# Input turn for the projections: second half of x transposed on the Vector engine, with matching permuted rows of w_in

A Trainium2 kernel in raw Bass, reviewed for correctness before it was run.

## The reference

~~~python
import math
import jax
import jax.numpy as jnp
from jax import lax
import numpy as np
D_MODEL = 2048
BATCH = 1
SEQ = 256
DEPTH = 1
CHUNK = 64
MIX_WIDTH = D_MODEL
GLA_HEADS = 4
GLA_DV = MIX_WIDTH // 2 // GLA_HEADS
GLA_DK = GLA_DV // 2
GLA_GATE_RANK = 16
GLA_TAU = 16.0
RET_HEADS = 4
RET_DV = MIX_WIDTH // 2 // RET_HEADS
RET_DK = RET_DV
ROPE_BASE = 10000.0
PEER_HEADS = 8
PEER_NKEYS = 128
PEER_N = PEER_NKEYS * PEER_NKEYS
PEER_QDIM = 256
PEER_TOPK = 16
PEER_TOKEN_BLOCK = 128
LN_EPS = 1e-5
DEEPNORM_ALPHA = (2 * DEPTH) ** 0.25
DEEPNORM_BETA = (8 * DEPTH) ** -0.25
PROJ_SIZES = (GLA_HEADS * GLA_DK, GLA_HEADS * GLA_DK, GLA_HEADS * GLA_DV, GLA_HEADS * GLA_DV, GLA_GATE_RANK,
              RET_HEADS * RET_DK, RET_HEADS * RET_DK, RET_HEADS * RET_DV, RET_HEADS * RET_DV)
PROJ_COLS = sum(PROJ_SIZES)
VALUE_SLOTS = (2, 7)
kernel_name = "hybrid_gla_retention_peer_block"
def _layer_norm(x, g, b):
    xf = x.astype(jnp.float32)
    mu = jnp.mean(xf, -1, keepdims=True)
    var = jnp.mean(jnp.square(xf - mu), -1, keepdims=True)
    return ((xf - mu) * lax.rsqrt(var + LN_EPS) * g + b).astype(x.dtype)
def _head_norm(o, gain, center):
    of = o.astype(jnp.float32)
    if center:
        of = of - jnp.mean(of, -1, keepdims=True)
    y = of * lax.rsqrt(jnp.mean(jnp.square(of), -1, keepdims=True) + LN_EPS)
    return y.reshape(o.shape[0], o.shape[1], -1) * gain
def _to_chunks(t):
    b, s, h, d = t.shape
    return t.reshape(b, s // CHUNK, CHUNK, h, d).transpose(1, 0, 3, 2, 4)
def _from_chunks(t):
    nc, b, h, c, d = t.shape
    return t.transpose(1, 0, 3, 2, 4).reshape(b, nc * c, h, d)
def _scan_states(decay, u):
    def step(s, inp):
        d_i, u_i = inp
        return d_i * s + u_i, s
    _, s_prev = lax.scan(step, jnp.zeros(u.shape[1:], u.dtype), (decay, u))
    return s_prev
def _rotary(t, pos):
    half = t.shape[-1] // 2
    inv = ROPE_BASE ** (-jnp.arange(half, dtype=jnp.float32) / half)
    ang = pos.astype(jnp.float32)[:, None] * inv[None, :]
    cos = jnp.cos(ang)[None, :, None, :]
    sin = jnp.sin(ang)[None, :, None, :]
    t1, t2 = t[..., :half], t[..., half:]
    return jnp.concatenate([t1 * cos - t2 * sin, t1 * sin + t2 * cos], -1).astype(t.dtype)
def _gla_chunk_causal(q, k, v, log_a):
    dk = q.shape[-1]
    qc = _to_chunks(q * dk ** -0.5)
    kc = _to_chunks(k)
    vc = _to_chunks(v)
    bc = jnp.cumsum(_to_chunks(log_a), axis=3)
    b_last = bc[:, :, :, -1:, :]
    u = jnp.einsum('nbhcd,nbhce->nbhde', kc * jnp.exp(b_last - bc), vc).astype(jnp.float32)
    s_prev = _scan_states(jnp.exp(b_last[:, :, :, 0, :])[..., None], u)
    o_inter = jnp.einsum('nbhcd,nbhde->nbhce', qc * jnp.exp(bc), s_prev)
    def intra(args):
        q_i, k_i, v_i, b_i = args
        dec = jnp.exp(-jnp.abs(b_i[:, :, :, None, :] - b_i[:, :, None, :, :]))
        a = jnp.einsum('bhnd,bhmd,bhnmd->bhnm', q_i, k_i, dec)
        return jnp.einsum('bhnm,bhme->bhne', a, v_i)
    o_intra = lax.map(intra, (qc, kc, vc, bc))
    return _from_chunks(o_inter + o_intra)
def _retention_chunk_causal(q, k, v):
    dk = q.shape[-1]
    h = q.shape[2]
    log_gamma = jnp.log(1.0 - 2.0 ** (-5.0 - jnp.arange(h, dtype=jnp.float32)))
    idx = jnp.arange(CHUNK, dtype=jnp.float32)
    qc = _to_chunks(q)
    kc = _to_chunks(k * dk ** -0.5)
    vc = _to_chunks(v)
    k_dec = jnp.exp(log_gamma[:, None] * (CHUNK - 1.0 - idx)[None, :])[None, None, :, :, None]
    q_dec = jnp.exp(log_gamma[:, None] * (idx + 1.0)[None, :])[None, None, :, :, None]
    d_intra = jnp.exp(log_gamma[:, None, None] * jnp.abs(idx[:, None] - idx[None, :]))
    u = jnp.einsum('nbhcd,nbhce->nbhde', kc * k_dec, vc).astype(jnp.float32)
    nc = qc.shape[0]
    chunk_decay = jnp.broadcast_to(jnp.exp(log_gamma * CHUNK)[None, None, :, None, None], (nc, 1, h, 1, 1))
    s_prev = _scan_states(chunk_decay, u)
    o_inter = jnp.einsum('nbhcd,nbhde->nbhce', qc, s_prev) * q_dec
    a = jnp.einsum('nbhcd,nbhmd->nbhcm', qc, kc) * d_intra
    o_intra = jnp.einsum('nbhcm,nbhme->nbhce', a, vc)
    return _from_chunks(o_inter + o_intra)
def _hybrid_mixer(h, w_in, w_gate_up, b_gate, gla_g, ret_g, w_out):
    b, s, _ = h.shape
    proj = jnp.einsum('bsd,dn->bsn', h, w_in)
    splits = np.cumsum(PROJ_SIZES)[:-1].tolist()
    gq, gk, gv, gr, glr, rq, rk, rv, rr = jnp.split(proj, splits, axis=-1)
    log_a = jax.nn.log_sigmoid((glr @ w_gate_up + b_gate).astype(jnp.float32)) / GLA_TAU
    o_gla = _gla_chunk_causal(gq.reshape(b, s, GLA_HEADS, GLA_DK), gk.reshape(b, s, GLA_HEADS, GLA_DK),
                              gv.reshape(b, s, GLA_HEADS, GLA_DV), log_a.reshape(b, s, GLA_HEADS, GLA_DK))
    o_gla = _head_norm(o_gla, gla_g, False) * jax.nn.silu(gr)
    pos = jnp.arange(s)
    o_ret = _retention_chunk_causal(_rotary(rq.reshape(b, s, RET_HEADS, RET_DK), pos),
                                    _rotary(rk.reshape(b, s, RET_HEADS, RET_DK), pos),
                                    rv.reshape(b, s, RET_HEADS, RET_DV))
    o_ret = _head_norm(o_ret, ret_g, True) * jax.nn.silu(rr)
    out = jnp.concatenate([o_gla, o_ret], axis=-1) @ w_out
    return out.astype(h.dtype)
def _peer(h, w_q, subkeys, u_tab, v_tab):
    b, s, d = h.shape
    t = b * s
    tb = PEER_TOKEN_BLOCK
    xt = h.reshape(t, d)
    q = (xt @ w_q).reshape(t, PEER_HEADS, 2, PEER_QDIM // 2)
    scores = jnp.einsum('thpd,hpkd->thpk', q, subkeys).astype(jnp.float32)
    vals, idx = lax.top_k(scores, PEER_TOPK)
    cand_s = (vals[:, :, 0, :, None] + vals[:, :, 1, None, :]).reshape(t, PEER_HEADS, -1)
    cand_i = (idx[:, :, 0, :, None] * PEER_NKEYS + idx[:, :, 1, None, :]).reshape(t, PEER_HEADS, -1)
    top_s, sel = lax.top_k(cand_s, PEER_TOPK)
    experts = jnp.take_along_axis(cand_i, sel, axis=-1).reshape(t // tb, tb, -1)
    gates = jax.nn.softmax(top_s, axis=-1).reshape(t // tb, tb, -1)
    def block(args):
        xb, eb, gb = args
        act = jax.nn.gelu(jnp.einsum('tkd,td->tk', u_tab[eb], xb).astype(jnp.float32), approximate=False)
        return jnp.einsum('tk,tkd->td', (gb * act).astype(xb.dtype), v_tab[eb])
    out = lax.map(block, (xt.reshape(t // tb, tb, d), experts, gates))
    return out.reshape(b, s, d).astype(h.dtype)
def setup_inputs(seed: int = 0) -> dict:
    key = jax.random.key(seed)
    ks = jax.random.split(key, 16)
    f32 = jnp.float32
    def nrm(k, shape, scale):
        return jax.random.normal(k, shape, f32) * scale
    col_scale = jnp.concatenate([jnp.full((n,), DEEPNORM_BETA if i in VALUE_SLOTS else 1.0, f32)
                                 for i, n in enumerate(PROJ_SIZES)])
    return {
        "x": nrm(ks[0], (BATCH, SEQ, D_MODEL), 1.0),
        "w_in": nrm(ks[1], (DEPTH, D_MODEL, PROJ_COLS), D_MODEL ** -0.5) * col_scale,
        "w_gla_gate_up": nrm(ks[2], (DEPTH, GLA_GATE_RANK, GLA_HEADS * GLA_DK), GLA_GATE_RANK ** -0.5),
        "b_gla_gate": nrm(ks[3], (DEPTH, GLA_HEADS * GLA_DK), 0.1),
        "gla_norm_g": 1.0 + nrm(ks[4], (DEPTH, GLA_HEADS * GLA_DV), 0.02),
        "ret_norm_g": 1.0 + nrm(ks[5], (DEPTH, RET_HEADS * RET_DV), 0.02),
        "w_out": nrm(ks[6], (DEPTH, MIX_WIDTH, D_MODEL), MIX_WIDTH ** -0.5 * DEEPNORM_BETA),
        "ln1_g": 1.0 + nrm(ks[7], (DEPTH, D_MODEL), 0.02),
        "ln1_b": nrm(ks[8], (DEPTH, D_MODEL), 0.02),
        "w_peer_q": nrm(ks[9], (DEPTH, D_MODEL, PEER_HEADS * PEER_QDIM), D_MODEL ** -0.5),
        "peer_subkeys": nrm(ks[10], (DEPTH, PEER_HEADS, 2, PEER_NKEYS, PEER_QDIM // 2), (PEER_QDIM // 2) ** -0.5),
        "peer_u": nrm(ks[11], (DEPTH, PEER_N, D_MODEL), D_MODEL ** -0.5),
        "peer_v": nrm(ks[12], (DEPTH, PEER_N, D_MODEL), DEEPNORM_BETA),
        "ln2_g": 1.0 + nrm(ks[13], (DEPTH, D_MODEL), 0.02),
        "ln2_b": nrm(ks[14], (DEPTH, D_MODEL), 0.02),
    }
def reference(x, w_in, w_gla_gate_up, b_gla_gate, gla_norm_g, ret_norm_g, w_out, ln1_g, ln1_b,
              w_peer_q, peer_subkeys, peer_u, peer_v, ln2_g, ln2_b):
    h = x
    for l in range(DEPTH):
        mix = _hybrid_mixer(h, w_in[l], w_gla_gate_up[l], b_gla_gate[l], gla_norm_g[l], ret_norm_g[l], w_out[l])
        h = _layer_norm(DEEPNORM_ALPHA * h + mix, ln1_g[l], ln1_b[l])
        ffn = _peer(h, w_peer_q[l], peer_subkeys[l], peer_u[l], peer_v[l])
        h = _layer_norm(DEEPNORM_ALPHA * h + ffn, ln2_g[l], ln2_b[l])
    return h
_drawn_inputs = setup_inputs
def setup_inputs(seed=0):
    import zlib
    import numpy as np
    out = dict(_drawn_inputs(seed))
    spreads = {}
    factors = {'gla_norm_g': 3.24, 'ret_norm_g': 3.302, 'ln2_g': 2.781, 'ln2_b': 2.788}
    for name, (base, spread) in spreads.items():
        noise = np.random.default_rng([zlib.crc32(name.encode()), seed]).standard_normal(out[name].shape)
        drawn = base * np.exp(spread * noise) if base else spread * noise
        out[name] = jnp.asarray(drawn.astype(out[name].dtype))
    for name, factor in factors.items():
        out[name] = (out[name] * factor).astype(out[name].dtype)
    return out
~~~

## The kernel before

This version passed the check below.

Parts that the change does not touch are left out, as marked.

~~~python
import numpy as np
from contextlib import ExitStack
import concourse.bass as bass
from concourse import mybir
F32 = mybir.dt.float32
F32R = mybir.dt.float32r
U32 = mybir.dt.uint32
ALU = mybir.AluOpType
ACT = mybir.ActivationFunctionType
AX = mybir.AxisListType
P = 128
T, D = 256, 2048
TT, KT = T // P, D // P
CH = 64
NCH = T // CH
GH, GDK, GDV = 4, 128, 256
RH, RDK, RDV = 4, 256, 256
RANK = 16
PH, NK, TOPK = 8, 128, 16
COL = 512
EPS = 1e-5
ALPHA = 2 ** 0.25
LOW = -3.0e38
GQ, GV, GLR = 0, 1024, 3072
RQ, RV = GLR + RANK, GLR + RANK + 2048
U_PICK, U_TURN, U_SPREAD = 25, 51, 64
FAR = 768
S_CHUNK, S_FIRST = (5, 4), 2
S_PAIR = sum(S_CHUNK)
S_SLOTS = S_CHUNK[0]
S_PAIRS = P // S_PAIR
LN2_TURN = P // 4 - 1
LAST_DVE = 320
LAST_POOL = (D - 2 * COL - LAST_DVE) // 2
UR = 6
U_UNROLL = 72
U_TWO = 48
A_END, V_END, B_END, O_END, Q_END = 6, 10, 14, 18, 22
STEPS = 8
VRING = 8
LEAD = 3
RING, HI_RING = 8, 4
LEVELS = 6
LOG_GAMMA = np.log(1.0 - 2.0 ** (-5.0 - np.arange(RH, dtype=np.float32))).astype(np.float32)
KEEP = {"ident": P, "iota": P}
MIX = {"cos": T, "sin": T, "scan": T, "masks": (LEVELS + 1) * P, "decay": 3 * RH * P}
def constants():
    c = {}
    c["ident"] = np.eye(P, dtype=np.float32)
    c["iota"] = np.broadcast_to(np.arange(P, dtype=np.float32), (P, P))
    half = RDK // 2
    inv = np.float32(10000.0) ** (-np.arange(half, dtype=np.float32) / np.float32(half))
    ang = np.arange(T, dtype=np.float32)[None, :] * inv.astype(np.float32)[:, None]
    c["cos"], c["sin"] = np.cos(ang), np.sin(ang)
# ... lines 55 to 67 left out
def build(nc, x, w_in, w_up, b_gate, gla_g, ret_g, w_out, ln1_g, ln1_b, w_q, subkeys, peer_u, peer_v,
          ln2_g, ln2_b, keep_c, mix_c, out):
    ctx = ExitStack()
    with ctx:
        sem = lambda name: ctx.enter_context(nc.semaphore(name))
        base = -(-nc.sbuf_base // 64) * 64
        K = 1024
        def at(name, off, shape, dt=F32):
            return nc.alloc_sbuf_tensor_at(name, shape, dt, offset=base + off)
        BIG, HT, WRK, CST = 0, 128 * K, 160 * K, 200 * K
        act_w = at("act_w", BIG, [P, 2, T // 4, P // 2, 4])
        xT = at("xT", HT, [P, 2, KT, T], F32R)
        xT_hi, xT_lo = xT[:, 0], xT[:, 1]
        raw = at("raw", BIG, [P, RING, 2 * COL])
        w_lo = at("w_lo", BIG, [P, RING, 2 * COL], F32R)
        w_hi = at("w_hi", BIG + 32 * K, [P, HI_RING, 2 * COL], F32R)
        proj_v = at("proj_v", BIG + 64 * K, [P, TT, 4 * COL])
        proj_n = at("proj_n", BIG + 96 * K, [P, 24, T])
        mixc = at("mixc", WRK, [P, sum(MIX.values())])
        x_sb = at("x_sb", WRK + 13 * K, [P, TT, D])
        o_sb = at("o_sb", WRK + 13 * K, [P, TT, D])
        gains = at("gains", BIG + 96 * K, [P, D])
        glr_raw = at("glr_raw", BIG + 80 * K, [P, KT, P])
        glr_both = at("glr_both", BIG + 64 * K, [P, KT, P], F32R)
        glr_x = at("glr_x", CST, [P, T])
        wup = at("wup", WRK + 37 * K, [P, GH * GDK])
        small = at("small", CST + 6656, [P, 200])
        keepc = at("keepc", CST + 1536, [P, sum(KEEP.values())])
        b_cum, lvl_e, k_out, a_gla = (at(n, BIG + (48 + 4 * i) * K, [P, 4, T]) for i, n in enumerate(("b_cum", "lvl_e", "k_out", "a_gla")))
        lvl_q, lvl_k = at("lvl_q", BIG + 120 * K, [P, 4, T]), at("lvl_k", BIG + 124 * K, [P, 4, T])
        q_in = at("q_in", WRK + 29 * K, [P, 4, T])
        a_far = at("a_far", WRK + 33 * K, [P, GH, P])
# ... lines 100 to 134 left out
        HALF = D // 2
# ... lines 136 to 152 left out
        h1_dram = nc.dram_tensor("h1_dram", [T, D], F32, kind="Internal").ap()
        NEAR = P * (P // 2) * P
        act_dram = nc.dram_tensor("act_dram", [2 * NEAR, 1], F32, kind="Internal").ap()
        act_near = act_dram[0:NEAR].rearrange("(j n) o -> j (n o)", j=P)
        act_far = act_dram[NEAR:2 * NEAR].rearrange("(i j t) o -> i j (t o)", j=P, t=P)
        at_dram = nc.dram_tensor("at_dram", [P, 2 * P], U32, kind="Internal").ap()
        gate_dram = nc.dram_tensor("gate_dram", [P, P], F32, kind="Internal").ap()
# ... lines 160 to 177 left out
        LOW_ROW = 32
        STACK = LOW_ROW + RANK
        wup_sb = wup[0:STACK, :]
        glrT = at("glrT", CST + 4608, [P, T])
        ps = ctx.enter_context(nc.psum_tensor("ps", [P, 8, 512], F32))
# ... lines 183 to 189 left out
        def by_four(row):
            return row.rearrange("p (q t) -> p q t", t=4)
        def u_bank(i):
            return bank((0, 1, 7)[i % 3])
        def slot(j, f):
            return (4 * j + f) % UR
        keep_in, mix_in, glrw_in, wup_in = sem("keep_in"), sem("mix_in"), sem("glrw_in"), sem("wup_in")
        wup_zero, glr_half = sem("wup_zero"), sem("glr_half")
        x_in = [sem(f"x_in{i}") for i in range(4)]
        x_half, raw_half, hi_half, lo_half = sem("x_half"), sem("raw_half"), sem("hi_half"), sem("lo_half")
        raw_in = [sem(f"raw_in{i}") for i in range(RING)]
        step_free, hi_done, lo_done, acc_free = sem("step_free"), sem("hi_done"), sem("lo_done"), sem("acc_free")
        tr_done, tr_hi, tr_lo = sem("tr_done"), sem("tr_hi"), sem("tr_lo")
        glrw_hi, glrw_lo, glr_done, glrT_done, logit_done = (sem(n) for n in ("glrw_hi", "glrw_lo", "glr_done", "glrT_done", "logit_done"))
        logsig_act, b_done, decay_act, decay_d, decay_done = (sem(n) for n in ("logsig_act", "b_done", "decay_act", "decay_d", "decay_done"))
        lvl_diff, lvl_exp, lvl_ready, lvl_mm, lvl_acc = (sem(n) for n in ("lvl_diff", "lvl_exp", "lvl_ready", "lvl_mm", "lvl_acc"))
        far_sb, lvl_free, o_mm, o_norm = sem("far_sb"), sem("lvl_free"), sem("o_mm"), sem("o_norm")
        rot_done, rs_mm, ra_done, ro_mm, ro_norm = (sem(n) for n in ("rot_done", "rs_mm", "ra_done", "ro_mm", "ro_norm"))
        sig_done, stat_done, rstd_done, gains_in = (sem(n) for n in ("sig_done", "stat_done", "rstd_done", "gains_in"))
        x2_in, ln1_in, y_half, h1_out, h1_in, h1_made = (sem(n) for n in ("x2_in", "ln1_in", "y_half", "h1_out", "h1_in", "h1_made"))
        ln1_rows_in = sem("ln1_rows_in")
        n_block = sem("n_block")
        busy_rows = sem("busy_rows")
        sk_in, sk_mm, sk_sb, score_mm, score_sb = (sem(n) for n in ("sk_in", "sk_mm", "sk_sb", "score_mm", "score_sb"))
        soft_d, soft_e, ijg_done, ijg_mm, ijg_sb = (sem(n) for n in ("soft_d", "soft_e", "ijg_done", "ijg_mm", "ijg_sb"))
# ... lines 215 to 220 left out
        v_hi_done, m_hi_done, v_lo_done, v_free, sum_done = sem("v_hi_done"), sem("m_hi_done"), sem("v_lo_done"), sem("v_free"), sem("sum_done")
        tok_in, picks_done, picks_out, picks_in, gate_in = (sem(n) for n in ("tok_in", "picks_done", "picks_out", "picks_in", "gate_in"))
        near_out, far_done = sem("near_out"), sem("far_done")
        far_out = [sem(f"far_out{s}") for s in range(2)]
        act_in = [sem(f"act_in{s}") for s in range(2)]
        row_in = [sem(f"row_in{s}") for s in range(S_SLOTS)]
        row_added, far_added = sem("row_added"), sem("far_added")
        last_in, y_done, y_pool, out_done = sem("last_in"), sem("y_done"), sem("y_pool"), sem("out_done")
        v_late, late_hi, late_lo, bank_read, gain_ps, shift_ps, shift_done, n_done = (sem(n) for n in ("v_late", "late_hi", "late_lo", "bank_read", "gain_ps", "shift_ps", "shift_done", "n_done"))
        ln_stat, ln_rstd = sem("ln_stat"), sem("ln_rstd")
        win = w_in[0]
        w_rows = lambda w, k: w[2 * k * P:2 * (k + 1) * P, :].rearrange("(k p) n -> p k n", p=P)
        wq_rows = w_q[0].rearrange("(q f l) n -> q l f n", q=4, f=KT)
        u_rows = peer_u[0].rearrange("(i b l) (q d) -> i q l b d", b=4, l=32, q=4)
        v_rows = peer_v[0].rearrange("(i j) d -> i j d", j=P)
        def raw_count(g):
            return 16 * (g + 1) if not isinstance(g, int) or g < O_END else 16 * O_END + 64 * (g + 1 - O_END)
        def used(g, k=STEPS - 1):
            return RING + STEPS * g + k + 1
        def freed(g):
            return g + 1 if g < A_END - 2 else g + 1 - (A_END - 2)
        block = ctx.enter_context(nc.Block())
        @block.sync
        def _(sp):
            def load_step(g, k, w, col):
                sp.wait_ge(step_free, STEPS * g + k + 1)
                sp.dma_start(raw[:, k, :].rearrange("p (k n) -> p k n", k=2), w_rows(w, k)[:, :, bass.ds(col, COL)]).then_inc(raw_in[k], 16)
            def load(g, w, col):
                for k in range(STEPS):
                    load_step(g, k, w, col)
            sp.sem_inc(step_free, RING)
            x_cols = lambda c0, n: (x_sb[:, :, c0:c0 + n], x[0].rearrange("(a p) d -> p a d", p=P)[:, :, c0:c0 + n])
            sp.dma_start(*x_cols(0, COL // 2)).then_inc(x_half, 16)
            sp.dma_start(raw[:, 0, 0:COL], win[0:P, GQ:GQ + COL]).then_inc(raw_half, 16)
            sp.dma_start(raw[:, 0, COL:2 * COL], win[P:2 * P, GQ:GQ + COL]).then_inc(raw_in[0], 16)
            load_step(0, 1, win, GQ)
            sp.dma_start(*x_cols(COL // 2, COL // 2)).then_inc(x_in[0], 16)
            for b in range(1, 4):
                load_step(0, 2 * b, win, GQ)
                sp.dma_start(*x_cols(b * COL, COL)).then_inc(x_in[b], 16)
                load_step(0, 2 * b + 1, win, GQ)
            sp.dma_start(glr_raw[:], win[:, GLR:GLR + P].rearrange("(k p) n -> p k n", p=P)).then_inc(glrw_in, 16)
            sp.wait_ge(wup_zero, 1)
            sp.dma_start(wup[0:RANK, :], w_up[0]).then_inc(wup_in, 16)
            sp.dma_start(wup[LOW_ROW:STACK, :], w_up[0]).then_inc(wup_in, 16)
            with nc.allow_non_contiguous_dma(reason="512 bias values, one channel a partition"):
                sp.dma_start(bias4, b_gate[0].rearrange("(h p) -> p h", p=P)).then_inc(wup_in, 16)
            with nc.allow_non_contiguous_dma(reason="two constants a token"):
                sp.dma_start(tok[:], keep_c[:, 2 * P:2 * P + 2]).then_inc(tok_in, 16)
            load(1, win, GQ + COL)
            sp.dma_start(mixc[:], mix_c).then_inc(mix_in, 16)
            with sp.Fori(2, A_END) as g:
                load(g, win, RQ + (g - 2) * COL)
            for g in range(A_END, B_END):
                half, first = divmod(g - A_END, 4)
                load(g, win, (GV if first < 2 else RV) + 2 * COL * half + COL * (first % 2))
                if g == V_END + 1:
                    sp.wait_ge(ro_mm, RH)
                    sp.dma_start(x_again[:], x[0].rearrange("(a p) d -> p a d", p=P)).then_inc(x2_in, 16)
                    with nc.allow_non_contiguous_dma(reason="2 x 2048 values, one channel a partition"):
                        for n, w in enumerate((ln1_g, ln1_b)):
                            for q in range(4):
                                sp.dma_start(ln_rows[32 * q:32 * q + 32, n, :], w[0].rearrange("(q f l) -> q l f", q=4, f=KT)[q]).then_inc(ln1_in, 16)
                if g == A_END + 2:
                    sp.wait_ge(lvl_acc, LEVELS)
# ... lines 286 to 290 left out
            for k in range(STEPS):
                load_step(O_END - 1, k, w_out[0], (O_END - 1 - B_END) * COL)
                if k % 2:
                    dst, row, c = (ln1g_sb, ln1_g, half_row(k // 2)) if k < 4 else (ln1b_sb, ln1_b, half_row(k // 2 - 2))
                    sp.dma_start(dst[:, c], row[0:1, c].to_broadcast([P, HALF])).then_inc(ln1_rows_in, 16)
            sp.wait_ge(acc_free, freed(B_END + 1))
            sp.dma_start(sk_raw[:], subkeys[0].rearrange("h s k d -> k (h s) d")).then_inc(sk_in, 16)
            for g in range(O_END, Q_END):
                col = (g - O_END) * COL
                for k in range(STEPS):
                    sp.wait_ge(step_free, STEPS * g + k + 1)
                    for q in range(4):
                        sp.dma_start(raw[32 * q:32 * q + 32, k, :].rearrange("p (k n) -> p k n", k=2),
                                     wq_rows[q][:, 2 * k:2 * k + 2, col:col + COL]).then_inc(raw_in[k], 16)
                if g == O_END + 1:
                    sp.wait_ge(h1_made, TT)
                    sp.dma_start(h1_dram.rearrange("(a p) d -> p a d", p=P), h1_rows[:]).then_inc(h1_out, 16)
            sp.wait_ge(h1_out, 16)
            sp.wait_ge(tr_lo, 24)
            def load_u(i, s):
                for q in range(4):
                    sp.dma_start(u_raw[s][32 * q:32 * q + 32, :].rearrange("p (b d) -> p b d", b=4),
                                 u_rows[bass.ds(i, 1), q].rearrange("i l b d -> l (i b) d")).then_inc(u_in[s], 16)
            load_u(0, 0)
            load_u(1, 1)
# ... lines 316 to 325 left out
            def far_store(n, s):
                sp.wait_ge(far_done, n + 1)
                sp.dma_start(act_far[bass.ds(n, 1)].rearrange("i j t -> (i j) t"), far_act[:, s, :]).then_inc(far_out[s], 16)
            with sp.Fori(U_TWO // 2, P // 4 + 2) as ii:
                for s in range(2):
# ... lines 331 to 338 left out
            def load_v(i, s, freed=None, halves=range(2)):
                for h in halves:
                    if freed is not None:
                        sp.wait_ge(v_free, freed + 2 * s + h + 1)
                    sp.dma_start(v_raw[:, 2 * s + h, :], v_rows[bass.ds(i, 1), :, half_row(h)].rearrange("i j d -> j (i d)")).then_inc(v_in[s], 16)
            def quarters_read(left):
                sp.wait_ge(uparts_free, UR + 4 * P - left)
# ... lines 346 to 376 left out
            for ii in range(P // 4 - 3, P // 4):
                for s in range(4 if ii < P // 4 - 1 else 2):
                    load_v(ii * 4 + s, s, ii * 8)
                if ii == LN2_TURN:
                    sp.wait_ge(far_added, 1)
                    for h in range(2):
                        sp.dma_start(ln2g_sb[:, half_row(h)], ln2_g[0:1, half_row(h)].to_broadcast([P, HALF])).then_inc(last_in, 16)
            def store(a, c0, n, done, count):
                sp.wait_ge(done, count)
                sp.dma_start(out[0, a * P:(a + 1) * P, c0:c0 + n], h1_again[:, a, c0:c0 + n]).then_inc(out_done, 16)
            for b in range(2):
                store(0, b * COL, COL, y_done, b + 1)
            store(0, 2 * COL, COL, y_pool, 1)
            store(0, 3 * COL, COL, y_pool, 2)
            for b in range(2):
                store(1, b * COL, COL, y_done, 3 + b)
            store(1, D - 2 * LAST_POOL, LAST_POOL, y_pool, 3)
            store(1, 2 * COL, LAST_DVE, y_done, 5)
            store(1, D - LAST_POOL, LAST_POOL, y_pool, 4)
            sp.wait_ge(out_done, 16 * (TT * 4 + 1))
        def act_turn(act, use, c):
            act.wait_ge(tr_done, use * 8 + c + 1)
            act.activation(xT_hi[:, 2 * c:2 * c + 2, :].rearrange("p a b -> p (a b)"), bank(4 + c % 4), ACT.Copy).then_inc(tr_hi, 1)
        def act_scaled_turn(act, c):
            act.wait_ge(tr_done, 16 + c + 1)
            for k in range(2):
                z, kt = bank(4 + c % 4)[:, k * T:(k + 1) * T], 2 * c + k
                act.activation(z, z, ACT.Identity, bias=ln_rows[:, 1, kt:kt + 1], scale=ln_rows[:, 0, kt:kt + 1])
            act.drain()
            act.activation(xT_hi[:, 2 * c:2 * c + 2, :].rearrange("p a b -> p (a b)"), bank(4 + c % 4), ACT.Copy).then_inc(tr_hi, 1)
        @block.scalar
        def _(act):
            def hi_steps(g, ks):
                for k in ks:
                    act.wait_ge(raw_in[k], raw_count(g))
                    act.wait_ge(step_free, used(g, k - HI_RING))
                    act.activation(w_hi[:, k % HI_RING, :], raw[:, k, :], ACT.Copy).then_inc(hi_done, 1)
            def evac_n(g, dst, tile):
                act.wait_ge(step_free, used(g))
                act.activation(dst[:, tile:tile + 4, :], bank(2 * (g % 2), 2).rearrange("p (a b) -> p a b", a=4), ACT.Copy).then_inc(acc_free, 1)
            def evac_t(g):
                act.wait_ge(step_free, used(g))
                act.activation(proj_v[:, :, (g - A_END) * COL:(g - A_END + 1) * COL], ps[:, 2 * (g % 2):2 * (g % 2) + 2, :], ACT.Copy).then_inc(acc_free, 1)
            def gate(g):
                act.wait_ge(step_free, used(g))
                if g > V_END:
                    act.wait_ge(acc_free, freed(g + 1))
                act.activation(sig[:], ps[:, 2 * (g % 2):2 * (g % 2) + 2, :], ACT.Sigmoid).then_inc(sig_done, 1)
            def level_exp(l):
# ... lines 426 to 430 left out
                act.activation(lvl_x, lvl_e[:].rearrange("p h t -> p (h t)"), ACT.Exp, scale=-1.0).then_inc(lvl_exp, 1)
            def later_turns(g, use, lead=LEAD):
                for k in range(4, STEPS):
                    hi_steps(g, (k,))
# ... lines 435 to 437 left out
            act.dma_start(keepc[:], keep_c[:, 0:2 * P]).then_inc(keep_in, 16)
            act.wait_ge(raw_half, 16)
            act.activation(w_hi[:, 0, 0:COL], raw[:, 0, 0:COL], ACT.Copy).then_inc(hi_half, 1)
            act_turn(act, 0, 0)
            act.wait_ge(raw_in[0], 16)
            act.activation(w_hi[:, 0, COL:2 * COL], raw[:, 0, COL:2 * COL], ACT.Copy).then_inc(hi_done, 1)
            hi_steps(0, (1,))
            act_turn(act, 0, 1)
            hi_steps(0, (2,))
            act_turn(act, 0, 2)
            hi_steps(0, (3,))
            later_turns(0, 0, lead=3)
            act.wait_ge(glrw_in, 16)
            act.activation(glr_both[:], glr_raw[:], ACT.Copy).then_inc(glrw_hi, 1)
            hi_steps(1, range(4))
            evac_n(0, proj_n, 0)
            hi_steps(1, (4,))
            act.wait_ge(glr_done, 1)
            act.activation(glr_x[0:STACK, :], bank(4)[0:STACK, T:2 * T], ACT.Copy).then_inc(glr_half, 1)
            hi_steps(1, (5, 6))
            act.wait_ge(logit_done, 1)
            act.wait_ge(wup_in, 48)
            for h in range(GH):
                act.activation(lvl_e[:, h, :], bank(5, 2)[:, h * T:(h + 1) * T], ACT.Abs, bias=bias4[:, h:h + 1])
            act.drain()
# ... lines 463 to 497 left out
            for c in range(4):
                act.wait_ge(sk_mm, c + 1)
                act.activation(skT[:, 4 * c:4 * c + 4, :].rearrange("p a b -> p (a b)"), bank(4 + c), ACT.Copy).then_inc(sk_sb, 1)
            act.wait_ge(ln1_in, 128)
            for c in range(4):
# ... lines 503 to 506 left out
            def evac_scores(n):
                if n == 0:
                    act.wait_ge(h1_made, TT)
                act.wait_ge(score_mm, n + 1)
                act.activation(scores[:, :, 4 * n:4 * n + 4, :].rearrange("p a r k -> p a (r k)"), ps[:, 4 + 2 * (n % 2):6 + 2 * (n % 2), :], ACT.Copy).then_inc(score_sb, 1)
            for g in range(O_END + 1, Q_END):
                hi_steps(g, (0,))
# ... lines 514 to 519 left out
            def u_high(ii, j, fs):
                for f in fs:
                    act.wait_ge(ut_done, ii * 24 + 4 * j + f + 1)
                    act.activation(u_hi[:, slot(j, f), :], u_t[:, slot(j, f), :], ACT.Copy).then_inc(uhi_done, 1)
            def cross(ii, j, late):
                act.wait_ge(uparts_free, ii * 24 + 4 * j + UR + 4)
                act.activation(cross_sb[late][:], u_bank(j)[:, T:2 * T], ACT.Copy).then_inc(cross_done, 1)
            def gelu(ii, j, far):
                act.wait_ge(u_sum, ii * 6 + j + 1)
# ... lines 529 to 539 left out
            def ones(n):
                act.activation(act_w[:, 1, 4 * n:4 * n + 4].rearrange("p q (a i) t -> p (q a) (i t)", i=P // 4), iota.unsqueeze(1).to_broadcast([P, 8, P]),
                               ACT.Copy, bias=1.0, scale=0.0).then_inc(ones_done, 1)
            u_high(0, 0, range(4))
            u_high(0, 1, (0, 1))
# ... lines 545 to 549 left out
            act.wait_ge(score_sb, 4)
            act.activation(iota_ps, iota, ACT.Copy).then_inc(iota_done, 1)
            with act.Fori(1, 5) as ii:
                for j in range(6):
# ... lines 554 to 559 left out
            for i in range(U_TURN // 6 * 6, U_SPREAD + 2):
                u_tile(i // 6, i % 6, 1)
                if i == U_TURN + 1:
                    act.wait_ge(ijg_mm, 1)
                    act.activation(pick_i[:], bank(4)[:, 0:T], ACT.Copy).then_inc(ijg_sb, 1)
                    act.wait_ge(picks_done, 1)
                    act.dma_start(at_dram, pick_at[:].rearrange("p s k -> p (s k)")).then_inc(picks_out, 16)
# ... lines 567 to 586 left out
            def v_first(s):
                act.wait_ge(v_in[s], 32)
                act.wait_ge(uparts_free, UR + 4 * (P - 1) + 2 * s + 1)
                act.activation(v_hi[:, 2 * s, :], v_raw[:, 2 * s, :], ACT.Copy).then_inc(v_hi_done, 1)
                act.wait_ge(spread_free, P - U_SPREAD)
                act.activation(by_four(m_hi[:, s, :]), tile_w(0, s), ACT.Copy).then_inc(m_hi_done, 1)
                if s:
                    cross(P // 6, 1, 1)
                    gelu(P // 6, 1, True)
                act.wait_ge(uparts_free, UR + 4 * (P - 1) + 2 * s + 2)
                act.activation(v_hi[:, 2 * s + 1, :], v_raw[:, 2 * s + 1, :], ACT.Copy).then_inc(v_hi_done, 1)
            def m_high(dst, i, half, done):
                act.activation(by_four(dst), tile_w(half, i - P // 2 * half), ACT.Copy).then_inc(done, 1)
            def v_high(ii, s, half):
                act.wait_ge(v_in[s], ii * 32 + 32)
                act.wait_ge(v_free, ii * 8 + 2 * s + 5)
                act.activation(v_hi[:, 2 * (s % 2), :], v_raw[:, 2 * s, :], ACT.Copy).then_inc(v_hi_done, 1)
                act.wait_ge(v_free, ii * 8 + 2 * s + 6)
                m_high(m_hi[:, s % 2, :], ii * 4 + s, half, m_hi_done)
                act.activation(v_hi[:, 2 * (s % 2) + 1, :], v_raw[:, 2 * s + 1, :], ACT.Copy).then_inc(v_hi_done, 1)
            def v_high_late(t):
                act.wait_ge(v_late, 64)
                for h in range(2):
                    act.activation(v_hi_late[:, 2 * t + h, :], v_late_raw[:, 2 * t + h, :], ACT.Copy).then_inc(late_hi, 1)
                m_high(m_hi4[:, 2 + t, :], P - 2 + t, 1, late_hi)
            for s in range(2):
# ... lines 613 to 630 left out
            for s in range(2):
                act.wait_ge(v_in[s], P // 4 * 32)
                act.activation(v_hi_end[:, 2 * s, :], v_raw[:, 2 * s, :], ACT.Copy).then_inc(v_hi_done, 1)
                m_high(m_hi4[:, s, :], P - 4 + s, 1, m_hi_done)
            for s in range(2):
                act.activation(v_hi_end[:, 2 * s + 1, :], v_raw[:, 2 * s + 1, :], ACT.Copy).then_inc(v_hi_done, 1)
            def last_scaled(a, c, n):
                act.wait_ge(shift_done, n)
# ... lines 639 to 641 left out
            for b in range(4):
                act.wait_ge(bank_read, b + 1)
                act.activation(bank(b), ln2g_sb[:, b * COL:(b + 1) * COL], ACT.Copy).then_inc(gain_ps, 1)
            for b in (2, 3):
                last_scaled(0, slice(b * COL, (b + 1) * COL), 1)
            for b in range(3):
                act.wait_ge(bank_read, 5 + b)
                act.activation(bank(4 + b), ln2b_sb[:, b * COL:(b + 1) * COL], ACT.Copy).then_inc(shift_ps, 1)
            for n in (2, 1):
                last_scaled(1, slice(D - n * LAST_POOL, D - (n - 1) * LAST_POOL), 2)
# ... lines 652 to 658 left out
        def part(row, f0, n):
            return row.rearrange("p (q f l) -> p q f l", q=4, f=KT)[:, :, f0:f0 + n, :]
        def turn_lo(dve, use, c):
            dve.wait_ge(tr_hi, use * 8 + c + 1)
            sl = slice(2 * c, 2 * c + 2)
            dve.tensor_tensor(xT_lo[:, sl, :].rearrange("p a b -> p (a b)"), bank(4 + c % 4),
                              xT_hi[:, sl, :].rearrange("p a b -> p (a b)").bitcast(F32), ALU.subtract).then_inc(tr_lo, 1)
        @block.vector
        def _(dve):
            def w_low(k, done):
                dve.tensor_tensor(w_lo[:, k, 0:COL], raw[:, k, 0:COL], w_hi[:, k, 0:COL].bitcast(F32), ALU.subtract).then_inc(done, 1)
            dve.memset(hot_j[:, 0:2, :], 1.0).then_inc(busy_rows, 1)
            dve.memset(power[:], -0.5)
            dve.memset(wup_sb, 0.0).then_inc(wup_zero, 1)
            dve.wait_ge(hi_half, 1)
            w_low(0, lo_half)
            turn_lo(dve, 0, 0)
            dve.wait_ge(hi_done, 2)
            w_low(1, lo_half)
            for c in range(1, 8):
                turn_lo(dve, 0, c)
            dve.wait_ge(glrw_hi, 1)
            dve.tensor_tensor(glr_both[:, :, LOW_ROW:STACK], glr_raw[:, :, 0:RANK], glr_both[:, :, 0:RANK].bitcast(F32), ALU.subtract).then_inc(glrw_lo, 1)
            dve.wait_ge(glr_half, 1)
            dve.tensor_tensor(glrT[0:STACK, :], bank(4)[0:STACK, 0:T], glr_x[0:STACK, :], ALU.add).then_inc(glrT_done, 1)
            dve.wait_ge(logit_done, 1)
            dve.wait_ge(wup_in, 48)
            dve.wait_ge(logsig_act, 1)
            for h in range(GH):
                dve.tensor_scalar(k_out[:, h, :], bank(5, 2)[:, h * T:(h + 1) * T], bias4[:, h:h + 1], 0.0, ALU.add, ALU.min)
            dve.wait_ge(mix_in, 16)
            dve.drain()
            dve.tensor_tensor(k_out[:], k_out[:], lvl_k[:], ALU.subtract)
            dve.drain()
# ... lines 693 to 697 left out
            chunks = lambda t: t[:].rearrange("p h (c n) -> p (h c) n", n=CH)
            dve.tensor_tensor(chunks(lvl_q), chunks(b_cum)[:, :, CH - 1:CH].to_broadcast([P, GH * NCH, CH]), chunks(b_cum), ALU.subtract).then_inc(decay_d, 1)
            gq, gk = proj_n[:, 0:4, :], proj_n[:, 4:8, :]
            dve.wait_ge(acc_free, 2 + 2)
# ... lines 702 to 743 left out
            for l in range(LEVELS):
# ... lines 745 to 747 left out
                if l:
                    dve.wait_ge(lvl_ready, l)
                dve.tensor_tensor(blocks(lvl_e), bb, bb[:, :, m - 1:m].to_broadcast([P, GH * T // (2 * m), 2 * m]), ALU.subtract).then_inc(lvl_diff, 1)
                if l % 2 == 0:
                    rotate(2 + l // 2)
# ... lines 753 to 840 left out
            def ln1_block(f0, n, a):
                dve.wait_ge(ln_rstd, 1 + a)
                dve.tensor_scalar(in_perm(n_perm[:, a, :], f0, n), part(y_sb[:, a, :], f0, n), mv[:, a, 0:1], rstd[:, a:a + 1],
                                  ALU.subtract, ALU.mult).then_inc(n_block, 1)
            dve.wait_ge(y_half, 1)
            y_last(0)
# ... lines 847 to 1168 left out
        def _(pool):
            def lo_steps(g, ks):
                for k in ks:
                    pool.wait_ge(hi_done, STEPS * g + k + 1)
                    pool.tensor_tensor(w_lo[:, k, :], raw[:, k, :], w_hi[:, k % HI_RING, :].bitcast(F32), ALU.subtract).then_inc(lo_done, 1)
            def ln_power(n, c):
                pool.wait_ge(ln_stat, n)
# ... lines 1176 to 1180 left out
            for k in range(2):
                pool.wait_ge(hi_done, k + 1)
                pool.tensor_tensor(w_lo[:, k, COL:2 * COL], raw[:, k, COL:2 * COL], w_hi[:, k, COL:2 * COL].bitcast(F32), ALU.subtract).then_inc(lo_done, 1)
            lo_steps(0, range(2, STEPS))
            with pool.Fori(1, V_END) as g:
# ... lines 1186 to 1202 left out
            def u_low(ii, n):
                r = n % UR
                pool.wait_ge(uhi_done, ii * 24 + n + 1)
                pool.tensor_tensor(u_lo[:, r, :], u_t[:, r, :], u_hi[:, r, :].bitcast(F32), ALU.subtract).then_inc(ulo_done, 1)
            with pool.Fori(0, P // 6) as ii:
                for n in range(24):
# ... lines 1209 to 1211 left out
            def act_gather(k):
                n, j = divmod(k, S_PAIR)
                h = j // S_CHUNK[0]
                if n and j in (0, S_CHUNK[0]):
                    pool.wait_ge(act_in[h], 16 * S_CHUNK[h] * n)
                pool.indirect_dma_start(sp_w[:, k:k + 1], None, act_dram, bass.IndirectOffsetOnAxis(ap=sp_at[:, 0, k:k + 1], axis=0)).then_inc(act_in[h], 16)
            def row_gather(k):
                n, j = divmod(k, S_PAIR)
# ... lines 1220 to 1223 left out
                c = j % S_SLOTS
                pool.indirect_dma_start(sp_rows[:, c, :], None, peer_v[0], bass.IndirectOffsetOnAxis(ap=sp_at[:, 1, k:k + 1], axis=0), element_offset=D - FAR).then_inc(row_in[c], 16)
            pool.wait_ge(spread_mm, P - U_SPREAD)
            pool.wait_ge(hot_done, P - U_SPREAD)
# ... lines 1228 to 1267 left out
        def _(pe):
            by_tile = lambda s, a, k: s[:, a, k * P:(k + 1) * P]
            def turn(src, use, c, ready, n):
                q = use * 8 + c
                pe.wait_ge(ready, n)
                if c >= 4:
                    pe.wait_ge(tr_lo, q - 3)
                for k in range(2):
                    for a in range(TT):
                        o = (k * TT + a) * P
                        ins = pe.transpose(bank(4 + c % 4)[:, o:o + P], by_tile(src, a, 2 * c + k), ident)
                ins.then_inc(tr_done, 1)
            def three(o, lh, ll, rh, rl, start, stop, lint=False):
                pe.matmul(o, lh, rh, start=start, stop=False, skip_group_check=lint)
                pe.matmul(o, lh, rl, start=False, stop=False, skip_group_check=lint)
                return pe.matmul(o, ll, rh, start=False, stop=stop, skip_group_check=lint)
            def acc_wait(g):
                if A_END - 2 <= g < A_END + 2:
                    pe.wait_ge(rot_done, g - (A_END - 2) + 1)
                else:
                    pe.wait_ge(acc_free, freed(g))
            def steps_n(g, ks=range(STEPS), between=None):
                for k in ks:
                    if k == 0:
# ... lines 1292 to 1307 left out
            def steps_t(g, ks=range(STEPS)):
                for k in ks:
# ... lines 1310 to 1318 left out
                    ins.then_inc(step_free, 1)
            def turned_group(g, steps, src, use, ready, lead=LEAD):
                for c in range(lead):
                    turn(src, use, c, *ready(c))
                for k in range(STEPS):
                    pe.wait_ge(tr_lo, 8 * use + k + 1)
                    steps(g, (k,))
                    if k + lead < 8:
                        turn(src, use, k + lead, *ready(k + lead))
            pe.sem_inc(acc_free, 2)
            def keep_busy(o, operand, n):
                for _ in range(n):
                    pe.matmul(o, operand[:, 0:P], operand, start=True, stop=True)
            pe.wait_ge(busy_rows, 1)
            keep_busy(bank(7)[:, 0:T], hot_j[:, 0:2, :].rearrange("p a b -> p (a b)"), 4)
            pe.wait_ge(keep_in, 16)
            ready = lambda c: (x_in[c // 2] if c else x_half, 16)
            turn(x_sb, 0, 0, *ready(0))
            for k in range(STEPS):
                pe.wait_ge(tr_lo, k + 1)
                if k < 2:
                    steps_n(0, (k,), between=lambda: turn(x_sb, 0, k + 1, *ready(k + 1)))
                else:
                    steps_n(0, (k,))
                if 0 < k < 6:
                    turn(x_sb, 0, k + 2, *ready(k + 2))
            pe.wait_ge(glrw_lo, 1)
            for kt in range(KT):
                ins = pe.matmul(bank(4), glr_both[:, kt, :], xT[:, :, kt, :], start=kt == 0, stop=kt == KT - 1)
            ins.then_inc(glr_done, 1)
            steps_n(1, range(3))
            pe.wait_ge(wup_in, 48)
            pe.wait_ge(glrT_done, 1)
            for h in range(GH):
                ins = pe.matmul(bank(5, 2)[:, h * T:(h + 1) * T], wup_sb[:, h * P:(h + 1) * P], glrT[0:STACK, :], start=True, stop=True)
            ins.then_inc(logit_done, 1)
            steps_n(1, range(3, STEPS))
            steps_n(2)
# ... lines 1357 to 1400 left out
            def gla_out(h):
                head_out(h, lambda h, a: head_t(a_gla, h, a), lambda h: a_far[:, h, :], 0).then_inc(o_mm, 1)
            def ret_out(h):
                head_out(h, lambda h, a: a_ret[:, h, a, :], lambda h: a_ret[:, h, 2, :], 1).then_inc(ro_mm, 1)
            steps_t(A_END + 1)
            steps_t(A_END + 2, range(4))
# ... lines 1407 to 1437 left out
            for k in range(STEPS):
                pe.wait_ge(tr_lo, 8 + k + 1)
                steps_t(B_END, (k,))
                if k < 4:
# ... lines 1442 to 1457 left out
            for c in range(4):
                for k in range(4):
                    ins = pe.transpose(bank(4 + c)[:, k * P:(k + 1) * P], sk_raw[:, 4 * c + k, :], ident)
                ins.then_inc(sk_mm, 1)
            pe.wait_ge(acc_free, freed(O_END))
            keep_busy(bank(0)[:, 0:T], xT_hi[:, KT - 1, :], 8)
            pe.wait_ge(sk_sb, 4)
            turned_group(O_END, steps_n, n_perm, 2, lambda c: (n_block, 2 * c + 2 if c < 2 else 2 * (c // 2) + 4), lead=4)
            def query_scores(n):
                pe.wait_ge(acc_free, freed(O_END + n + 2))
                if n >= 2:
                    pe.wait_ge(score_sb, n - 1)
# ... lines 1470 to 1475 left out
            for g in range(O_END + 1, Q_END):
                steps_n(g, range(4))
                if g == O_END + 1:
                    pe.wait_ge(tr_lo, 24)
                query_scores(g - O_END - 1)
                steps_n(g, range(4, STEPS))
# ... lines 1482 to 1579 left out
_INS = ["x", "w_in", "w_gla_gate_up", "b_gla_gate", "gla_norm_g", "ret_norm_g", "w_out", "ln1_g", "ln1_b",
        "w_peer_q", "peer_subkeys", "peer_u", "peer_v", "ln2_g", "ln2_b"]
def kernel(**inputs):
# ... lines 1583 to 1587 left out
    for name, a in [(n, inputs[n]) for n in _INS] + [("keep_c", keep_c), ("mix_c", mix_c)]:
        a = np.ascontiguousarray(a)
        arrays[f"in_{name}"] = a
        args.append(nc.dram_tensor(f"in_{name}", a.shape, mybir.dt.from_np(a.dtype), kind="ExternalInput").ap())
    args.append(nc.dram_tensor("out_0", (1, T, D), F32, kind="ExternalOutput").ap())
# ... lines 1593 to 1596 left out
~~~

## The change

The first projection group spends Tensor engine time and PSUM traffic turning all of x. This version keeps that path for the first four column pairs. The last 1024 columns arrive in 32-row blocks, the Vector engine transposes them 32×32 inside SBUF, and they are split into high and low parts there. The matching rows of `w_in` and of the gate weights are loaded in the same permuted order, so every contraction still sums the same products.

~~~diff
--- before.py
+++ after.py
@@ -38,8 +38,9 @@
 A_END, V_END, B_END, O_END, Q_END = 6, 10, 14, 18, 22
 STEPS = 8
 VRING = 8
 LEAD = 3
+X_TURNS = 4
 RING, HI_RING = 8, 4
 LEVELS = 6
 LOG_GAMMA = np.log(1.0 - 2.0 ** (-5.0 - np.arange(RH, dtype=np.float32))).astype(np.float32)
 KEEP = {"ident": P, "iota": P}
@@ -83,9 +84,11 @@
         w_hi = at("w_hi", BIG + 32 * K, [P, HI_RING, 2 * COL], F32R)
         proj_v = at("proj_v", BIG + 64 * K, [P, TT, 4 * COL])
         proj_n = at("proj_n", BIG + 96 * K, [P, 24, T])
         mixc = at("mixc", WRK, [P, sum(MIX.values())])
-        x_sb = at("x_sb", WRK + 13 * K, [P, TT, D])
+        x_first = at("x_first", WRK + 13 * K, [P, TT, D // 2])
+        x_perm = at("x_perm", WRK + 21 * K, [P, T // 32, D // 8])
+        x_t = at("x_t", HT + 16 * K, [P, KT, T])
         o_sb = at("o_sb", WRK + 13 * K, [P, TT, D])
         gains = at("gains", BIG + 96 * K, [P, D])
         glr_raw = at("glr_raw", BIG + 80 * K, [P, KT, P])
         glr_both = at("glr_both", BIG + 64 * K, [P, KT, P], F32R)
@@ -198,8 +201,9 @@
         x_in = [sem(f"x_in{i}") for i in range(4)]
         x_half, raw_half, hi_half, lo_half = sem("x_half"), sem("raw_half"), sem("hi_half"), sem("lo_half")
         raw_in = [sem(f"raw_in{i}") for i in range(RING)]
         step_free, hi_done, lo_done, acc_free = sem("step_free"), sem("hi_done"), sem("lo_done"), sem("acc_free")
+        x_turned = sem("x_turned")
         tr_done, tr_hi, tr_lo = sem("tr_done"), sem("tr_hi"), sem("tr_lo")
         glrw_hi, glrw_lo, glr_done, glrT_done, logit_done = (sem(n) for n in ("glrw_hi", "glrw_lo", "glr_done", "glrT_done", "logit_done"))
         logsig_act, b_done, decay_act, decay_d, decay_done = (sem(n) for n in ("logsig_act", "b_done", "decay_act", "decay_d", "decay_done"))
         lvl_diff, lvl_exp, lvl_ready, lvl_mm, lvl_acc = (sem(n) for n in ("lvl_diff", "lvl_exp", "lvl_ready", "lvl_mm", "lvl_acc"))
@@ -229,13 +233,16 @@
         v_late, late_hi, late_lo, bank_read, gain_ps, shift_ps, shift_done, n_done = (sem(n) for n in ("v_late", "late_hi", "late_lo", "bank_read", "gain_ps", "shift_ps", "shift_done", "n_done"))
         ln_stat, ln_rstd = sem("ln_stat"), sem("ln_rstd")
         win = w_in[0]
         w_rows = lambda w, k: w[2 * k * P:2 * (k + 1) * P, :].rearrange("(k p) n -> p k n", p=P)
+        win_rows = win[D // 2:D, :].rearrange("(q f l) n -> q l f n", q=4, f=KT // 2)
+        x_rows = x[0].rearrange("(b l) d -> l b d", l=32)[:, :, D // 2:D].rearrange("l b (q d) -> q l b d", q=4)
         wq_rows = w_q[0].rearrange("(q f l) n -> q l f n", q=4, f=KT)
         u_rows = peer_u[0].rearrange("(i b l) (q d) -> i q l b d", b=4, l=32, q=4)
         v_rows = peer_v[0].rearrange("(i j) d -> i j d", j=P)
-        def raw_count(g):
-            return 16 * (g + 1) if not isinstance(g, int) or g < O_END else 16 * O_END + 64 * (g + 1 - O_END)
+        def raw_count(g, k):
+            of_in, of_out, of_q = min(g + 1, B_END), min(max(g + 1 - B_END, 0), O_END - B_END), max(g + 1 - O_END, 0)
+            return (16 if k < X_TURNS else 64) * of_in + 16 * of_out + 64 * of_q
         def used(g, k=STEPS - 1):
             return RING + STEPS * g + k + 1
         def freed(g):
             return g + 1 if g < A_END - 2 else g + 1 - (A_END - 2)
@@ -243,24 +250,34 @@
         @block.sync
         def _(sp):
             def load_step(g, k, w, col):
                 sp.wait_ge(step_free, STEPS * g + k + 1)
+                if w is win and k >= X_TURNS:
+                    for q in range(4):
+                        sp.dma_start(raw[32 * q:32 * q + 32, k, :].rearrange("p (k n) -> p k n", k=2),
+                                     win_rows[q][:, 2 * (k - X_TURNS):2 * (k - X_TURNS) + 2, bass.ds(col, COL)]).then_inc(raw_in[k], 16)
+                    return
                 sp.dma_start(raw[:, k, :].rearrange("p (k n) -> p k n", k=2), w_rows(w, k)[:, :, bass.ds(col, COL)]).then_inc(raw_in[k], 16)
             def load(g, w, col):
                 for k in range(STEPS):
                     load_step(g, k, w, col)
             sp.sem_inc(step_free, RING)
-            x_cols = lambda c0, n: (x_sb[:, :, c0:c0 + n], x[0].rearrange("(a p) d -> p a d", p=P)[:, :, c0:c0 + n])
+            x_cols = lambda c0, n: (x_first[:, :, c0:c0 + n], x[0].rearrange("(a p) d -> p a d", p=P)[:, :, c0:c0 + n])
             sp.dma_start(*x_cols(0, COL // 2)).then_inc(x_half, 16)
             sp.dma_start(raw[:, 0, 0:COL], win[0:P, GQ:GQ + COL]).then_inc(raw_half, 16)
             sp.dma_start(raw[:, 0, COL:2 * COL], win[P:2 * P, GQ:GQ + COL]).then_inc(raw_in[0], 16)
             load_step(0, 1, win, GQ)
             sp.dma_start(*x_cols(COL // 2, COL // 2)).then_inc(x_in[0], 16)
-            for b in range(1, 4):
-                load_step(0, 2 * b, win, GQ)
-                sp.dma_start(*x_cols(b * COL, COL)).then_inc(x_in[b], 16)
-                load_step(0, 2 * b + 1, win, GQ)
-            sp.dma_start(glr_raw[:], win[:, GLR:GLR + P].rearrange("(k p) n -> p k n", p=P)).then_inc(glrw_in, 16)
+            load_step(0, 2, win, GQ)
+            sp.dma_start(*x_cols(COL, COL)).then_inc(x_in[1], 16)
+            load_step(0, 3, win, GQ)
+            for q in range(4):
+                sp.dma_start(x_perm[32 * q:32 * q + 32], x_rows[q]).then_inc(x_in[2], 16)
+            for k in range(X_TURNS, STEPS):
+                load_step(0, k, win, GQ)
+            sp.dma_start(glr_raw[:, 0:KT // 2], win[0:D // 2, GLR:GLR + P].rearrange("(k p) n -> p k n", p=P)).then_inc(glrw_in, 16)
+            for q in range(4):
+                sp.dma_start(glr_raw[32 * q:32 * q + 32, KT // 2:KT], win_rows[q][:, :, GLR:GLR + P]).then_inc(glrw_in, 16)
             sp.wait_ge(wup_zero, 1)
             sp.dma_start(wup[0:RANK, :], w_up[0]).then_inc(wup_in, 16)
             sp.dma_start(wup[LOW_ROW:STACK, :], w_up[0]).then_inc(wup_in, 16)
             with nc.allow_non_contiguous_dma(reason="512 bias values, one channel a partition"):
@@ -393,13 +410,19 @@
             store(1, D - 2 * LAST_POOL, LAST_POOL, y_pool, 3)
             store(1, 2 * COL, LAST_DVE, y_done, 5)
             store(1, D - LAST_POOL, LAST_POOL, y_pool, 4)
             sp.wait_ge(out_done, 16 * (TT * 4 + 1))
+        def turned(use, c):
+            return (0, X_TURNS, 8 + X_TURNS)[use] + c + 1
         def act_turn(act, use, c):
-            act.wait_ge(tr_done, use * 8 + c + 1)
+            if use == 0 and c >= X_TURNS:
+                act.wait_ge(x_turned, c - X_TURNS + 1)
+                act.activation(xT_hi[:, 2 * c:2 * c + 2, :], x_t[:, 2 * c:2 * c + 2, :], ACT.Copy).then_inc(tr_hi, 1)
+                return
+            act.wait_ge(tr_done, turned(use, c))
             act.activation(xT_hi[:, 2 * c:2 * c + 2, :].rearrange("p a b -> p (a b)"), bank(4 + c % 4), ACT.Copy).then_inc(tr_hi, 1)
         def act_scaled_turn(act, c):
-            act.wait_ge(tr_done, 16 + c + 1)
+            act.wait_ge(tr_done, turned(2, c))
             for k in range(2):
                 z, kt = bank(4 + c % 4)[:, k * T:(k + 1) * T], 2 * c + k
                 act.activation(z, z, ACT.Identity, bias=ln_rows[:, 1, kt:kt + 1], scale=ln_rows[:, 0, kt:kt + 1])
             act.drain()
@@ -407,9 +430,9 @@
         @block.scalar
         def _(act):
             def hi_steps(g, ks):
                 for k in ks:
-                    act.wait_ge(raw_in[k], raw_count(g))
+                    act.wait_ge(raw_in[k], raw_count(g, k))
                     act.wait_ge(step_free, used(g, k - HI_RING))
                     act.activation(w_hi[:, k % HI_RING, :], raw[:, k, :], ACT.Copy).then_inc(hi_done, 1)
             def evac_n(g, dst, tile):
                 act.wait_ge(step_free, used(g))
@@ -446,9 +469,9 @@
             hi_steps(0, (2,))
             act_turn(act, 0, 2)
             hi_steps(0, (3,))
             later_turns(0, 0, lead=3)
-            act.wait_ge(glrw_in, 16)
+            act.wait_ge(glrw_in, 80)
             act.activation(glr_both[:], glr_raw[:], ACT.Copy).then_inc(glrw_hi, 1)
             hi_steps(1, range(4))
             evac_n(0, proj_n, 0)
             hi_steps(1, (4,))
@@ -674,10 +697,22 @@
             w_low(0, lo_half)
             turn_lo(dve, 0, 0)
             dve.wait_ge(hi_done, 2)
             w_low(1, lo_half)
-            for c in range(1, 8):
+            def x_turn(c):
+                dve.wait_ge(x_in[2], 64)
+                n = c - X_TURNS
+                dve.transpose(x_t[:, 2 * c:2 * c + 2, :].rearrange("p f (b l) -> p b f l", l=32),
+                              x_perm[:, :, 64 * n:64 * (n + 1)].rearrange("p b (f l) -> p b f l", l=32)).then_inc(x_turned, 1)
+            for c in range(1, X_TURNS):
                 turn_lo(dve, 0, c)
+            x_turn(X_TURNS)
+            for c in range(X_TURNS, 8):
+                if c < 7:
+                    x_turn(c + 1)
+                dve.wait_ge(tr_hi, c + 1)
+                pair = slice(2 * c, 2 * c + 2)
+                dve.tensor_tensor(xT_lo[:, pair, :], x_t[:, pair, :], xT_hi[:, pair, :].bitcast(F32), ALU.subtract).then_inc(tr_lo, 1)
             dve.wait_ge(glrw_hi, 1)
             dve.tensor_tensor(glr_both[:, :, LOW_ROW:STACK], glr_raw[:, :, 0:RANK], glr_both[:, :, 0:RANK].bitcast(F32), ALU.subtract).then_inc(glrw_lo, 1)
             dve.wait_ge(glr_half, 1)
             dve.tensor_tensor(glrT[0:STACK, :], bank(4)[0:STACK, 0:T], glr_x[0:STACK, :], ALU.add).then_inc(glrT_done, 1)
@@ -1332,17 +1367,17 @@
             pe.wait_ge(busy_rows, 1)
             keep_busy(bank(7)[:, 0:T], hot_j[:, 0:2, :].rearrange("p a b -> p (a b)"), 4)
             pe.wait_ge(keep_in, 16)
             ready = lambda c: (x_in[c // 2] if c else x_half, 16)
-            turn(x_sb, 0, 0, *ready(0))
+            turn(x_first, 0, 0, *ready(0))
             for k in range(STEPS):
                 pe.wait_ge(tr_lo, k + 1)
                 if k < 2:
-                    steps_n(0, (k,), between=lambda: turn(x_sb, 0, k + 1, *ready(k + 1)))
+                    steps_n(0, (k,), between=lambda: turn(x_first, 0, k + 1, *ready(k + 1)))
                 else:
                     steps_n(0, (k,))
-                if 0 < k < 6:
-                    turn(x_sb, 0, k + 2, *ready(k + 2))
+                if k == 1:
+                    turn(x_first, 0, 3, *ready(3))
             pe.wait_ge(glrw_lo, 1)
             for kt in range(KT):
                 ins = pe.matmul(bank(4), glr_both[:, kt, :], xT[:, :, kt, :], start=kt == 0, stop=kt == KT - 1)
             ins.then_inc(glr_done, 1)
~~~

## The check

The check is the build for the chip, then a run in the instruction-level simulator with its race detector on. The run must end, and the outputs must be finite and agree with the reference within bounds. The ways it can end:

A. it passes
B. a data race: two accesses to the same memory (SBUF, PSUM or DRAM) that nothing orders, a PSUM bank conflict among them
C. a semaphore race: a wait that different increments can meet, or an increment or clear that is not ordered with a wait and can change what the wait sees
D. deadlock or hang: instructions wait on each other for ever, whether the build finds the cycle, the simulator stops, or the run times out
E. NaN or inf turns up in an output or on the way
F. wrong values: finite, but they differ from the reference by more than the check allows
G. a read of memory that was never written or still holds another tile's data, or an access out of bounds
H. the build refuses the kernel: no space, an operand or instruction that the hardware rules do not allow, or a check of the builder such as low-precision accumulation
I. the chip stops the program with an error

## The review, before the run

**Permutation, the largest risk.**
- `x_rows` puts `x[32b+l, 1024+256q+d]` at `x_perm[32q+l, b, d]`.
- The block transpose with `n = c - X_TURNS` gives `x_t[32q+l', 2c+f', 32b+l] = x[32b+l, 1024+256q+64n+32f'+l']`. So k-tile 8+f, partition 32q+l', holds column 1024+256q+32f+l'.
- `win_rows` with `q=4, f=KT // 2` puts row 1024+256q+32f+l on partition 32q+l. Step k takes f = 2(k-4) and 2(k-4)+1, which are k-tiles 2k and 2k+1. The two sides agree.
- Both halves of `glr_raw` follow the same split.
- All 14 groups that contract x load the permuted rows of `win` through `load_step`. `w_out` is a different object, so it keeps the plain layout that the turned `o_sb` needs.

**Memory.**
- `x_first` (8 KiB) and `x_perm` (8 KiB) fill exactly the old `x_sb` range, WRK+13K to WRK+29K.
- `x_t` at `HT + 16 * K` lies byte for byte on `xT_lo`. The subtract is therefore elementwise in place, with an F32 tile under an F32R one, as `raw` and `w_lo` already are.

**Order on `x_t`.**
- The Vector engine transposes and increments `x_turned`. ScalarE waits `c - X_TURNS + 1`, copies to `xT_hi` and increments `tr_hi`. The Vector engine waits `tr_hi >= c + 1`, then overwrites. This covers the write-after-read against ScalarE and the Vector engine's own read-after-write.
- The Trainium skill's VectorE page says same-engine order alone does not make a read-after-write safe. Here the path through ScalarE supplies the wait.
- `x_turn(c + 1)` touches a disjoint pair.
- PE reads pair c only after `tr_lo >= c + 1`. The last read of `x_perm` precedes `tr_lo` 7, so the old ordering of later writers in that range carries over.

**Counts.**
- `x_in[2]`: 4 DMAs make 64, and the wait is 64.
- `glrw_in`: 16 + 64 = 80, and the wait is 80.
- `raw_in[k]`: for k<4, 16 per `win` group. For k≥4, 64 per group through g=13, then 16 through g=17, then 64. `raw_count` reproduces this. At g=14, k=4 it gives 896 + 16 = 912. `step_free` keeps the next group's load behind consumption, so no later increment can satisfy an earlier wait.
- `tr_done`: use 0 now yields 4. `turned` starts use 1 at 4 and use 2 at 12.
- `tr_hi` and `tr_lo` still yield 8 in use 0, so `turn_lo` and the `q - 3` wait hold.

**Deadlock.**
- PE turns c=1 and c=2 inside steps 0 and 1, then c=3 at `k == 1`.
- ScalarE's turn 3 needs `tr_done` 4, which needs only steps 0 and 1. Turn 4 needs `x_turn(4)`, which follows `turn_lo` 3. Each later transpose is issued before the Vector engine waits on the previous pair.
- The x loads for g=0 need only the initial `RING` increments. No cycle appears.

**PSUM.** Banks 4–7 are each turned once in use 0. PE has waited `tr_lo` 8 before the gate matmul reuses bank 4.

**Indices and numerics.** PE reads `x_first` up to k-tile 7, which is column 1024. The transposes move fp32 unchanged, so the hi/lo split has the same precision as before. Operand shapes are equal, `[128, 8, 2, 32]`, with three free dimensions.

**Least trust: `raw_count`.** The old body guarded against a loop register with `not isinstance(g, int)`. The new one calls `min(g + 1, B_END)`, which needs a Python integer. Every visible `hi_steps` call passes one. The ScalarE helpers used beside it (`evac_n`, `evac_t`, `gate`) index banks with `g % 2` or compare g in Python, which suggests unrolled loops. A register call in the omitted lines would stop the build. The same omitted lines could hold a stale `x_sb` name, but the residual uses `x_again`.

Chances: A 0.86, B 0.03, C 0.01, D 0.02, E 0.01, F 0.02, G 0.01, H 0.04, I 0.00.

Forecast: A.

## The result

The version passed the check. It also gave the right result on a Trainium2 chip.

## Which parts matter

Each of these was run through the same check:

- the change without its part at lines 258 to 401 (from `for b in range(1, 4):`) of the kernel before: was refused by the build ("IndexError: slice (Some(1024), Some(1536), None) for dimension 2 is out of range [0, 1024] for [128, 2, 1024] /   line 1617, in kernel: build(nc, *args) /   line 250, in build: @block.sync")

## Why

The pass rests on one equality and several re-counted semaphores. Nearly all of it can be checked by reading.

**Row order.** By the Trainium skill's VectorE page, the Vector engine transposes 32×32 blocks only. The four blocks of partitions therefore keep their places, and with `x_rows` a k-tile gathers four separate runs of 32 columns.
- `x_rows` and `x_turn` put column 1024+256q+32f+l on partition 32q+l of k-tile 8+f.
- `win_rows`, with `"(q f l) n -> q l f n", q=4, f=KT // 2`, puts the same row of `w_in` there. Step k takes f = 2(k−4) and 2(k−4)+1.
- `glr_raw[32 * q:32 * q + 32, KT // 2:KT]` uses the same view.

A sum over rows does not depend on their order when both operands share it. If either weight load had kept plain rows, with its wait counts matched to it, the result would have been finite and wrong (not run).

**`x_t` on top of `xT_lo`.** Both start at `HT + 16 * K`. The transpose increments `x_turned`. ScalarE waits `c - X_TURNS + 1`, copies to `xT_hi` and increments `tr_hi`. The Vector engine waits `tr_hi` at `c + 1` and subtracts in place. One chain thus covers the read by ScalarE, the overwrite, and the Vector engine's read of its own earlier output. Without the wait on `tr_hi`, the subtract could run before `xT_hi` was written (not run).

**DMA counts.**
- `x_in[2]` gets 4×16 = 64, and the wait is 64.
- `glrw_in` gets 16 + 64 = 80, and the wait is 80. A wait left at 16 would have let ScalarE copy while other loads were in flight (not run).
- `raw_in[k]` for k ≥ 4 gets 64 in each of the 14 `win` groups, 16 in each of four `w_out` groups, then 64 again. `raw_count` gives 912 at g=14 and 1024 at g=18, as issued.
- Four DMAs share a semaphore, but each wait asks for their full sum, and `step_free` holds back the next group's load.

**Turn counts.** Use 0 now makes four Tensor engine turns, so `turned` starts the uses at 0, 4 and 12. With the old `16 + c + 1`, ScalarE would have waited for `tr_done` 17 at its first turn of use 2. In `turned_group` with `lead=4`, PE issues its first four turns, reaching 4+8+4 = 16, and then waits for `tr_lo` 17. That needs ScalarE's `tr_hi` 17, so neither would have moved (not run). The count of 8 for use 1 is taken from `turned`, since its turns lie in lines left out.

**Deadlock in use 0.** PE's fourth turn comes at `k == 1`, so ScalarE's four `tr_done` waits need only steps 0 and 1. On the Vector engine, `x_turn(c + 1)` stands before the wait for pair c, so ScalarE's next pair is already on its way.

**The run with a part left out.** With the old loads, `x_cols(b * COL, COL)` at b=2 asks for columns 1024 to 1536 of `x_first`, whose last dimension is 1024. The build refused that slice in `@block.sync`. This shows that the narrower `x_first` and the new loads must come together. The build stopped there, so the run says nothing of the row order, the counts or the waits.

**Not settled.** No run tested the row order, `raw_count`, `turned` or the in-place subtract by itself. No times are shown, so whether the change is faster is open. That `raw_count` never receives a loop register is likely, since the build and the run passed, but lines that could hold such a call are left out.

## On a chip

This version also gave the right result on a Trainium2 chip, so for that run nothing is left open about correctness. As the review notes, same-engine order alone does not make a read-after-write safe on the Vector engine. Here the code puts the `x_turned` and `tr_hi` waits between the transpose and the subtract of each pair.

## The review in hindsight

The forecast was right. The deciding step was the index algebra for `x_perm`, `x_t` and `win_rows`, carried through to "The two sides agree". The recount of `x_in[2]`, `raw_in`, `glrw_in` and `tr_done` then closed the ways in which a changed producer count could race or hang.

The place given the least trust was `raw_count` with a loop register. The review argued from the helpers used beside it that the loops are unrolled, and the passing build and run agree with that, though the lines left out are not shown.

One statement is "The last read of `x_perm` precedes `tr_lo` 7". `x_turn(7)` is issued before the subtract that raises `tr_lo` to 7, on the same engine, so that increment covers it. Its completion is also proved by `x_turned` 4, then `tr_hi` 8, then `tr_lo` 8. In the code shown, PE waits for `tr_lo` 8 in its last step of group 0.

The review checked the reads of `x_first` but did not list its loads. They cover columns 0–256, 256–512 and 512–1024, and this bound is what the run with the old loads broke.

## What to carry to other kernels

When a buffer is narrowed, recheck every slice taken from it: the run with the old loads was refused for exactly that. When a transpose works in 32×32 blocks, write out which row lands on which partition for both operands of the contraction, and follow every other weight that meets the same operand. When one DMA becomes four on the same semaphore, let each wait ask for the full sum, because by the Trainium skill's DMA page an intermediate value does not tell which bytes have landed, and check that no later DMA on that semaphore can be issued before that sum has landed.
